# A change to a kernel

A Trainium2 kernel in Tile for eight cores. Each change is traced through the code before it is run; then its result is given, and at the end why.

## The inputs

From the reference program:

~~~python
D_MODEL = 1024
BATCH = 1
SEQ = 2048
DEPTH = 1
CHUNK = 64
HEAD_DIM = 64
EPS = 1e-6
SWA_Q_HEADS = 8
SWA_KV_HEADS = 2
SWA_GROUP = SWA_Q_HEADS // SWA_KV_HEADS
WINDOW = 128
WINDOW_CHUNKS = WINDOW // CHUNK
SB_HEADS = 8
SB_BLOCK = 128
NUM_BUCKETS = 32
MAX_DISTANCE = 128
N_GROUPS = 4
EXPERTS_PER_GROUP = 8
N_EXPERTS = N_GROUPS * EXPERTS_PER_GROUP
TOP_K = 2
D_EXPERT = 512
ROW_BLOCK = 128
A_Q_WIDTH = SWA_Q_HEADS * HEAD_DIM
A_KV_WIDTH = SWA_KV_HEADS * HEAD_DIM
B_WIDTH = SB_HEADS * HEAD_DIM
N_BRANCH = 2
IN_WIDTHS = [A_Q_WIDTH, A_KV_WIDTH, A_KV_WIDTH, B_WIDTH, B_WIDTH, B_WIDTH, N_BRANCH * D_MODEL]
IN_WIDTH = sum(IN_WIDTHS)
IN_SPLITS = [int(v) for v in np.cumsum(IN_WIDTHS)[:-1]]
kernel_name = "hybrid_swa_stickbreak_hmoe_block"
_drawn_inputs = setup_float32
def setup_float32(seed: int = 0) -> dict:
    key = jax.random.key(0)
    ks = jax.random.split(key, 20)
    f32 = jnp.float32
    nrm = lambda k, shape, scale: jax.random.normal(k, shape, f32) * scale
    return {
        "x": nrm(ks[0], (BATCH, SEQ, D_MODEL), 1.0),
        "norm_mix_g": 1.0 + nrm(ks[1], (DEPTH, D_MODEL), 0.02),
        "w_in": nrm(ks[2], (DEPTH, D_MODEL, IN_WIDTH), D_MODEL ** -0.5),
        "b_gate": nrm(ks[3], (DEPTH, N_BRANCH * D_MODEL), 0.02),
        "qa_norm_g": 1.0 + nrm(ks[4], (DEPTH, HEAD_DIM), 0.02),
        "ka_norm_g": 1.0 + nrm(ks[5], (DEPTH, HEAD_DIM), 0.02),
        "sinks": nrm(ks[6], (DEPTH, SWA_Q_HEADS), 0.5),
        "rel_bias_table": nrm(ks[7], (NUM_BUCKETS, SWA_Q_HEADS), 0.1),
        "w_proj_a": nrm(ks[8], (DEPTH, A_Q_WIDTH, D_MODEL), A_Q_WIDTH ** -0.5),
        "w_proj_b": nrm(ks[9], (DEPTH, B_WIDTH, D_MODEL), B_WIDTH ** -0.5),
        "w_out": nrm(ks[10], (DEPTH, D_MODEL, D_MODEL), D_MODEL ** -0.5),
        "norm_ffn_g": 1.0 + nrm(ks[11], (DEPTH, D_MODEL), 0.02),
        "w_group": nrm(ks[12], (DEPTH, D_MODEL, N_GROUPS), D_MODEL ** -0.5),
        "b_group": nrm(ks[13], (DEPTH, N_GROUPS), 0.01),
        "w_router": nrm(ks[14], (DEPTH, D_MODEL, N_EXPERTS), D_MODEL ** -0.5),
        "b_router": nrm(ks[15], (DEPTH, N_GROUPS, EXPERTS_PER_GROUP), 0.01),
        "w1": nrm(ks[16], (DEPTH, N_EXPERTS, D_MODEL, D_EXPERT), D_MODEL ** -0.5),
        "w3": nrm(ks[17], (DEPTH, N_EXPERTS, D_MODEL, D_EXPERT), D_MODEL ** -0.5),
        "w2": nrm(ks[18], (DEPTH, N_EXPERTS, D_EXPERT, D_MODEL), D_EXPERT ** -0.5),
    }
def setup_float32(seed=0):
    import zlib
    import numpy as np
    out = dict(_drawn_inputs(seed))
    spreads = {}
    factors = {'b_gate': 5.142,
     'qa_norm_g': 8.0,
     'ka_norm_g': 7.195,
     'sinks': 8.0,
     'rel_bias_table': 3.117,
     'b_group': 14.067,
     'b_router': 4.218}
    for name, (base, spread) in spreads.items():
        noise = np.random.default_rng([zlib.crc32(name.encode()), seed]).standard_normal(out[name].shape)
        drawn = base * np.exp(spread * noise) if base else spread * noise
        out[name] = __import__('jax').numpy.asarray(drawn.astype(out[name].dtype))
    for name, factor in factors.items():
        out[name] = (out[name] * factor).astype(out[name].dtype)
    return out
def setup_inputs():
    return {k: jnp.asarray(v).astype(jnp.bfloat16) for k, v in setup_float32(0).items()}
~~~

## The kernel

This version passes the check below. Parts that the changes do not touch are left out, as marked.

~~~python
import math
import ml_dtypes
import numpy as np
import concourse.bass as bass
import concourse.tile as tile
from concourse import mybir
from concourse.kernels.custom_comms.operand import get_peer_info
from concourse.libnrt import ArmIdentity
BF = mybir.dt.bfloat16
F32 = mybir.dt.float32
F32R = mybir.dt.float32r
ACT = mybir.ActivationFunctionType
ALU = mybir.AluOpType
AX = mybir.AxisListType
GROUPS = [list(range(8))]
CAP = 32
PHYS = {ArmIdentity(k, n=128).logical: k for k in range(128)}
NEG = -30000.0
EPS = 1e-6
def input_shard_spec() -> dict[str, tuple]:
    eight = ("core_a", "core_b", "hbm")
    return {
        "rel_bias_table": (None, eight),
        "sinks": (None, eight),
    }
def _bucket_onehot():
    rel = np.arange(320) - 191
    n = np.abs(rel)
    nf = np.maximum(n, 1).astype(np.float32)
    large = 8 + (np.log(nf / np.float32(8)) / np.float32(math.log(16.0)) * np.float32(8)).astype(np.int32)
    large = np.minimum(large, 15)
    b = np.where(rel > 0, 16, 0) + np.where(n < 8, n, large)
    return (np.arange(32)[:, None] == b[None, :]).astype(np.float32)
def _consts():
# ... lines 35 to 46 left out
    iota = np.tile(np.arange(32, dtype=np.float32), (128, 1))
# ... lines 48 to 53 left out
    arr = np.concatenate([ident, negtri, negm, tris, ones, band, band0, iota, strip, lom, (i + j == 127), np.tile(np.arange(1, 17), (128, 1)), 2.0 * ident], axis=1)
# ... lines 55 to 63 left out
def kernel(tc: tile.TileContext, ins: dict, outs: list) -> None:
# ... lines 65 to 71 left out
    bscr = nc.dram_tensor("bscr", [1, 320], BF)
    V = nc.vector
    with (
        tc.sbuf_pool(name="const", bufs=1) as cp,
        tc.sbuf_pool(name="slab", bufs=1) as sl,
        tc.psum_pool(name="big", bufs=3) as pb,
        tc.psum_pool(name="acc", bufs=2) as pa,
    ):
        ET = mybir.EngineType
        order = tc.manual_schedule(engines={ET.PE, ET.Activation, ET.Pool, ET.SP, ET.DVE})
        order.__enter__()
        def big():
            return pb.tile([128, 1024], F32, tag="big", name="big")
        def acc():
            return pa.tile([128, 512], F32, tag="acc", name="acc")
        def accb():
            return pa.tile([128, 1024], BF, tag="acc", name="accb")
        def tmp(tag, shape, dt, bufs=1):
            return sl.tile(shape, dt, name=tag, tag=tag, bufs=bufs)
        pid = nc.sync.partition_id()
        pid_a = nc.scalar.partition_id()
        x_own = cp.tile([128, 2, 1024], BF, name="x_own")
        xv = ins["x"][0, :, :].rearrange("(c o i) d -> c o i d", c=4, o=8)
        for c in range(4):
            eng, pp = (nc.sync, pid) if c % 2 == 0 else (nc.scalar, pid_a)
            eng.dma_start(
                out=x_own[(c % 2) * 64:(c % 2) * 64 + 64, c // 2, :],
                in_=xv[c, bass.ds(pp, 1), :, :].rearrange("o i d -> (o i) d"),
            )
        NCON = carr.shape[1]
        con = cp.tile([128, NCON], BF, name="con")
        nc.gpsimd.dma_start(out=con[:, 0:128], in_=ctab[:, 0:128])
        gT = cp.tile([128, 8], BF, name="gT")
# ... lines 105 to 117 left out
        wch = sl.tile([128, 4096], BF, name="wch", tag="F2")[:, 0:3072].rearrange("p (k n) -> p k n", k=8)
        wct = sl.tile([128, 4096], BF, name="wc", tag="F1")
        wc = wct[:, 0:2560].rearrange("p (k n) -> p k n", k=8)
        wkr = wct[:, 2560:3584].rearrange("p (k n) -> p k n", k=8)
        wkb = sl.tile([128, 4096], BF, name="wkb", tag="C1")
# ... lines 123 to 126 left out
        kqb = sl.tile([128, 4096], BF, name="kqb", tag="K")
        kbx = kqb[:, 0:2048]
        qbx = kqb[:, 2048:4096]
        def load_wc(n):
            nc.sync.dma_start(out=wc[:, :, n * 64:(n + 1) * 64], in_=wv[:, :, bass.ds(offs[n], 64)])
        def hold(ap):
            V.memset(ap, 0.0)
# ... lines 134 to 139 left out
        hs = cp.tile([128, 1], BF, name="hs")
        gqk = cp.tile([128, 2], BF, name="gqk")
        mhalf = cp.tile([128, 8], F32, name="mhalf")
        V.memset(mhalf[:], -0.5)
        warm = cp.tile([128, 1], F32, name="warm")
        nc.scalar.activation(warm[:], mhalf[:, 0:1], ACT.Square)
        def rstd_of(dst, ss, n, nf=1):
            V.tensor_scalar(dst, ss, 1.0 / n, EPS, ALU.mult, ALU.add)
            nc.gpsimd.tensor_tensor(dst, dst, mhalf[:, 0:nf], ALU.pow)
        identf = cp.tile([128, 128], F32, name="identf")
        V.tensor_copy(identf[:], ident)
        xT = cp.tile([128, 2, 8, 128], BF, name="xT", tag="h2")
        rbo = cp.tile([128, 4, 64], F32, name="rbo")
        rs2 = cp.tile([128, 2], F32, name="rs2")
        onesf = cp.tile([128, 128], F32, name="onesf")
        V.memset(onesf[:], 1.0)
        o64 = cp.tile([64, 1], F32, name="o64")
        V.memset(o64[:], 1.0 / 64)
        gTf = cp.tile([128, 8], F32, name="gTf")
# ... lines 159 to 169 left out
        def own_rstd():
# ... lines 171 to 175 left out
            nc.gpsimd.tensor_tensor(rs2[:], rs2[:], mhalf[:, 0:2], ALU.pow)
            ps = acc()
            for j in range(2):
                dg = tmp("dg", [128, 128], F32, 2)
# ... lines 180 to 182 left out
        h01 = sl.tile([128, 2, 8, 512], BF, name="h01", tag="B01")
        h23 = sl.tile([128, 2, 8, 512], BF, name="h23", tag="B23")
        hall = [h01[:, 0], h01[:, 1], h23[:, 0], h23[:, 1]]
        rba = sl.tile([64, 4, 512], F32, name="rba", tag="F0")
        def mid_loads():
            nc.gpsimd.dma_start(out=kbx[64:128, 512:2048], in_=stab[:, 512:2048])
            nc.gpsimd.dma_start(out=wkr, in_=wv[:, :, 512:640])
            nc.gpsimd.dma_start(out=con[:, 384:1056], in_=ctab[:, 384:1056])
            nc.gpsimd.dma_start(out=con[:, 1120:NCON], in_=ctab[:, 1120:NCON])
            nc.gpsimd.memset(qbx[64:128, :], 0.0)
        with tc.collective(replica_groups=GROUPS, shared_outs=[h01[:], h23[:], rba[:]], sems=5) as cc:
            for c in (0, 4, 1, 2, 3):
                if c < 4:
# ... lines 196 to 202 left out
                    if c == 1:
                        mid_loads()
                else:
                    inc = cc.remote_dma_broadcast_einops(
                        rba[:], rbo[0:64],
# ... lines 208 to 213 left out
        tbl = cp.tile([32, 1], BF, name="tbl")
        nc.sync.dma_start(out=tbl[:], in_=ins["rel_bias_table"][:, :])
        ohs = cp.tile([32, 320], BF, name="ohs")
        nc.sync.dma_start(out=ohs[:], in_=otab[:, :])
        snk = cp.tile([128, 1], BF, name="snk")
        nc.sync.dma_start(out=snk[:], in_=ins["sinks"][:, :].to_broadcast([128, 1]))
        bg = cp.tile([128, 16], BF, name="bg")
        rb = cp.tile([128, 36], BF, name="rb")
        wr = cp.tile([128, 8, 36], BF, name="wr")
        def late_loads():
            nc.sync.dma_start(out=bg[:], in_=ins["b_gate"][0:1, :].rearrange("o (t p) -> p (o t)", p=128))
            nc.sync.dma_start(out=rb[:, 0:4], in_=ins["b_group"][0:1, :].to_broadcast([128, 4]))
            nc.sync.dma_start(out=rb[:, 4:36], in_=ins["b_router"][0:1, :, :].rearrange("o g e -> o (g e)").to_broadcast([128, 32]))
            nc.sync.dma_start(out=wr[:, :, 0:4], in_=ins["w_group"][0, :, :].rearrange("(k p) n -> p k n", p=128))
            nc.sync.dma_start(out=wr[:, :, 4:36], in_=ins["w_router"][0, :, :].rearrange("(k p) n -> p k n", p=128))
        wqf = sl.tile([128, 8, 64], F32, name="wqf", tag="qk")
        gTb = gTf[:].unsqueeze(2).to_broadcast([128, 8, 128])
        V.tensor_tensor(wch[:, :, 256:384], wc[:, :, 0:128], gTb, ALU.mult)
        for k in range(8):
            nc.scalar.activation(wqf[:, k, :], wc[:, k, 128:192], ACT.Copy, scale=gTf[:, k:k + 1])
        V.tensor_copy(wch[:, :, 0:64], wqf[:])
        V.tensor_tensor(wch[:, :, 192:256], wqf[:], wch[:, :, 0:64], ALU.subtract)
        for k in range(8):
            nc.scalar.activation(
                wch[:, k, 64:192].rearrange("p (v h l) -> p v h l", v=2, h=4),
                wc[:, k, 192:320].rearrange("p (v l h) -> p v h l", v=2, h=4), ACT.Copy, scale=gTf[:, k:k + 1])
        wkf = wkb[:, 2048:4096].bitcast(F32).rearrange("p (k n) -> p k n", k=8)
        def own_kw():
            nc.gpsimd.tensor_tensor(wkf, wkr, gTb, ALU.mult)
        def own_kw2():
            V.tensor_copy(wkh[:, :, 0:128], wkf)
            V.tensor_tensor(wkh[:, :, 128:256], wkf, wkh[:, :, 0:128], ALU.subtract)
        gq8 = cp.tile([128, 2], F32, name="gq8")
        snkf = cp.tile([128, 1], F32, name="snkf")
        lom = cp.tile([128, 1], F32, name="lom")
        def small_consts():
            V.tensor_copy(gq8[:, 1:2], gqk[:, 1:2])
            V.scalar_tensor_tensor(gq8[:, 0:1], gqk[:, 0:1], 0.125, hs[:], ALU.mult, ALU.mult)
            V.tensor_copy(snkf[:], snk[:])
        bias = cp.tile([128, 192], F32, name="bias")
        bias0 = cp.tile([128, 192], F32, name="bias0")
        brow = cp.tile([1, 320], BF, name="brow", tag="brow")
        brev = cp.tile([128, 192], BF, name="brev", tag="brow2")
        def bias_row():
            psb = acc()
            nc.tensor.matmul(psb[0:1, 0:320], tbl[:], ohs[:], start=True, stop=True)
            V.tensor_copy(brow[:], psb[0:1, 0:320])
            nc.sync.dma_start(out=bscr[:, :], in_=brow[:])
            nc.sync.dma_start(out=brev[:], in_=bass.AP(bscr, 0, [[1, 128], [1, 192]]))
        def bias_tile():
            psb2 = acc()
            nc.tensor.matmul(psb2[:, 0:192], flip, brev[:], start=True, stop=True)
            V.tensor_tensor(bias0[:], psb2[:, 0:192], band0, ALU.add)
            V.tensor_tensor(bias[:], psb2[:, 0:192], band, ALU.add)
        vvh = sl.tile([128, 4096], BF, name="vvh", tag="VH")
        vv = vvh[:, 0:2048].rearrange("p (t n) -> p t n", t=16)
        hT = vvh[:, 2048:4096].rearrange("p (c k i) -> p c k i", c=4, k=8)
        def own_h(ks):
            for k in ks:
                V.scalar_tensor_tensor(
                    hT[:, :, k, :].rearrange("p (j c) i -> p j c i", j=2),
                    xT[:, :, k, :].rearrange("p j (c i) -> p j c i", c=2), gTf[:, k:k + 1],
                    rbo[:].rearrange("p (j c) i -> p j c i", j=2), ALU.mult, ALU.mult)
        qaT = sl.tile([128, 2048], F32, name="qaT", tag="Q0")
        kaT = sl.tile([128, 2112], F32, name="kaT", tag="Q1")
        V.memset(kaT[:, 0:64], 0.0)
        s01 = sl.tile([128, 4608], BF, name="s01", tag="S01")
        s2t = sl.tile([128, 5376], BF, name="s2t", tag="S2")
        sp = [s01[:, 0:1280], s01[:, 1280:4608], s2t[:], None]
        DIAG = {0: 0, 1: 512, 3: 896, 2: 1024}
        last = [None]
        psAs = {}
        def sp_block(c, j):
            dd = j - 4 * c
            if dd < 0:
                return sp[c][:, j * 512:(j + 1) * 512], 0
            o = c * 2048 + DIAG[dd]
            return sp[c][:, o:o + 512 - 128 * dd], 128 * dd
        def qkv_b(c):
            cs = slice(c * 512, (c + 1) * 512)
            psB = acc()
            for k in range(8):
                nc.tensor.matmul(psB[:], wch[:, k, 256:384], hall[c][:, k, :], start=(k == 0), stop=(k == 7))
            V.scalar_tensor_tensor(qbx[0:64, cs], psB[0:64, :], 0.125, rba[:, c, :], ALU.mult, ALU.mult)
            V.tensor_tensor(kbx[0:64, cs], psB[64:128, :], rba[:, c, :], ALU.mult)
        def qkv_a(c, q):
            if q == 0:
                psAs[c] = big()
            psA = psAs[c]
            for k in range(8):
                nc.tensor.matmul(
                    psA[:, q * 256:(q + 1) * 256], hall[c][:, k, q * 128:(q + 1) * 128], wch[:, k, 0:256],
                    start=(k == 0), stop=(k == 7),
                )
        qks = {}
        r16 = cp.tile([128, 16], F32, name="r16")
        def qkv_norm(c):
            psA = psAs[c]
            if c == 0:
                psr4 = acc()
                for q in range(16):
                    nc.tensor.matmul(psr4[:, q:q + 1], rba[:, q // 4, (q % 4) * 128:(q % 4 + 1) * 128], o64[:], start=True, stop=True)
                V.tensor_copy(r16[:], psr4[:, 0:16])
            r4 = r16[:, 4 * c:4 * c + 4]
            psAv = psA[:].rearrange("p (q n) -> p q n", q=4)
            V.tensor_tensor(vv[:, 4 * c:4 * c + 4, :], psAv[:, :, 64:192], r4.unsqueeze(2).to_broadcast([128, 4, 128]), ALU.mult)
            qf = tmp("ya", [128, 4, 64], F32, 2)
            V.tensor_copy(qf[:], psAv[:, :, 0:64])
            V.tensor_tensor(qf[:], qf[:], psAv[:, :, 192:256], ALU.add)
            sq = tmp("sq", [128, 4, 128], F32)[:, :, 0:64]
            V.tensor_tensor(sq, qf[:], qf[:], ALU.mult)
            s4 = tmp("s4", [128, 4], F32, 2)
            V.tensor_reduce(s4[:], sq, AX.X, ALU.add)
            V.tensor_tensor(s4[:], s4[:], r4, ALU.mult)
            V.tensor_tensor(s4[:], s4[:], r4, ALU.mult)
            rstd_of(s4[:], s4[:], 64, 4)
            qks[c] = (qf, s4, r4)
        def qkv_norm2(c):
            qf, s4, r4 = qks[c]
            V.tensor_tensor(s4[:], s4[:], r4, ALU.mult)
            qk = tmp("qk", [128, 4, 2, 64], F32)
            V.tensor_tensor(qk[:], qf[:].unsqueeze(2).to_broadcast([128, 4, 2, 64]), s4[:].unsqueeze(2).unsqueeze(3).to_broadcast([128, 4, 2, 64]), ALU.mult)
            qks[c] = qk
        def qkv_t(c):
            cs = slice(c * 512, (c + 1) * 512)
            psT = acc()
            for q in range(4):
                nc.tensor.transpose(psT[:, q * 128:(q + 1) * 128].bitcast(F32R), qks[c][:, q, :, :].rearrange("p a d -> p (a d)").bitcast(F32R), identf[:].bitcast(F32R))
            V.tensor_scalar(qaT[:, cs], psT[:], gq8[:, 0:1], None, ALU.mult)
        kao = tmp("ya", [128, 4, 64], F32, 2)
        kfs = {}
        def own_k(j):
            ps = acc()
            for k in range(8):
                nc.tensor.matmul(ps[:, 0:256], xT[:, j, k, :], wkh[:, k, :], start=(k == 0), stop=(k == 7))
            kf = tmp("yb", [128, 2, 64], F32, 2)
            V.tensor_copy(kf[:].rearrange("p a d -> p (a d)"), ps[:, 0:128])
            V.tensor_tensor(kf[:].rearrange("p a d -> p (a d)"), kf[:].rearrange("p a d -> p (a d)"), ps[:, 128:256], ALU.add)
            GP = nc.gpsimd
            GP.tensor_tensor(kf[:], kf[:], rs2[:, j:j + 1].unsqueeze(2).to_broadcast([128, 2, 64]), ALU.mult)
            k2 = tmp("dg", [128, 2, 64], F32, 2)
            GP.tensor_tensor(k2[:], kf[:], kf[:], ALU.mult)
            kfs[j] = (kf, k2)
        def own_k2(j):
            kf, k2 = kfs[j]
            sk = tmp("sk", [128, 2], F32, 2)
            V.tensor_reduce(sk[:], k2[:], AX.X, ALU.add)
            rstd_of(sk[:], sk[:], 64, 2)
            nc.gpsimd.tensor_tensor(kf[:], kf[:], sk[:].unsqueeze(2).to_broadcast([128, 2, 64]), ALU.mult)
            kfs[j] = kf
        def own_kt():
            psT = acc()
            for j in range(2):
                nc.tensor.transpose(psT[:, j * 128:(j + 1) * 128], kfs[j][:].rearrange("p a d -> p (a d)"), identf[:])
            V.tensor_scalar(kao[:].rearrange("p c i -> p (c i)"), psT[:, 0:256], gq8[:, 1:2], None, ALU.mult)
            kav = kaT[:, 64:2112].rearrange("p (c n) -> p c n", c=4)
            with tc.collective(replica_groups=GROUPS, shared_outs=[kaT[:]], sems=1) as cc:
                inc = cc.remote_dma_broadcast_einops(
                    kav, kao[:], remote_sem=cc.sems[0], repeat="R p c i -> S p c (R i)")
                cc.wait_inc(cc.sems[0], inc, acquire=[kav])
        def z_pair(c, jp):
            cs = slice(c * 512, (c + 1) * 512)
            z = big()
            for d in range(2):
                nc.tensor.matmul(z[:, d * 512:(d + 1) * 512], kbx[:, (jp + d) * 128:(jp + d + 1) * 128], qbx[:, cs], start=True, stop=True)
            last[0] = nc.scalar.activation(sp[c][:, jp * 512:(jp + 2) * 512], z[:], ACT.Softplus)
        def z_diag(c):
            z = big()
            z2 = acc()
            for d in range(4):
                w = 512 - 128 * d
                dst = z2[:, 0:256] if d == 2 else z[:, DIAG[d]:DIAG[d] + w]
                nc.tensor.matmul(dst[:, 0:128], ident, negm, start=True, stop=False, skip_group_check=True)
                nc.tensor.matmul(dst, kbx[:, (4 * c + d) * 128:(4 * c + d + 1) * 128], qbx[:, c * 512 + d * 128:(c + 1) * 512], start=False, stop=True, skip_group_check=True)
            nc.scalar.activation(sp[c][:, c * 2048:c * 2048 + 1024], z[:], ACT.Softplus)
            last[0] = nc.scalar.activation(sp[c][:, c * 2048 + 1024:c * 2048 + 1280], z2[:, 0:256], ACT.Softplus)
        zb = cp.tile([128, 32], BF, name="zb")
        V.memset(zb[:], 0.0)
        def colsum(c):
            cs = slice(c * 512, (c + 1) * 512)
            S = acc()
            for g in range(2):
                o0 = 64 + 32 * g
                nc.tensor.matmul(S[o0:o0 + 32, :], zb[:], xT[:, 0, 0:4, :], start=True, stop=False, skip_group_check=True)
            nb = 4 * c + 4
            for j in range(nb):
                spj, lo = sp_block(c, j)
                o0 = 64 + 32 * (j % 2)
                i = j // 2
                nc.tensor.matmul(S[o0:o0 + 32, lo:512], strip[:, 15 - i:47 - i], spj, start=False, stop=(j >= nb - 2), skip_group_check=True)
            if c == 0:
                V.tensor_copy(lom[:], lomb[:, 0:1])
            hi = tmp("hi", [128, 512], BF)
            V.tensor_copy(hi[64:128, :], S[64:128, :])
            V.scalar_tensor_tensor(qbx[64:128, cs], hi[64:128, :], lom[64:128, :], S[64:128, :], ALU.mult, ALU.add)
        wgs = []
        def load_wg(g):
            wg = sl.tile([128, 8, 512], BF, name=f"wg{g}", tag=f"C{g % 2}")
            if g == 0:
                hold(wg[0:1, 0, 0:1])
            nc.sync.dma_start(out=wg[:], in_=wv[:, :, 2304 + g * 512:2304 + (g + 1) * 512])
            wgs.append(wg)
        es = {}
        ss_ = {}
        def swa_scores(c):
            psS = big()
            for q in range(4):
                t = 4 * c + q
                nc.tensor.matmul(psS[:, q * 256:q * 256 + 192], qaT[:, t * 128:(t + 1) * 128].bitcast(F32R), kaT[:, t * 128:t * 128 + 192].bitcast(F32R), start=True, stop=True)
            s = tmp("s", [128, 4, 192], F32, 2)
            psSv = psS[:].rearrange("p (q n) -> p q n", q=4)[:, :, 0:192]
            if c == 0:
                V.tensor_tensor(s[:, 0, :], psSv[:, 0, :], bias0[:], ALU.add)
                V.tensor_tensor(s[:, 1:4, :], psSv[:, 1:4, :], bias[:].unsqueeze(1).to_broadcast([128, 3, 192]), ALU.add)
            else:
                V.tensor_tensor(s[:], psSv, bias[:].unsqueeze(1).to_broadcast([128, 4, 192]), ALU.add)
            m = tmp("m", [128, 4], F32, 2)
            V.tensor_reduce(m[:], s[:], AX.X, ALU.max)
            V.tensor_scalar(m[:], m[:], snkf[:], -1.0, ALU.max, ALU.mult)
            ss_[c] = (s, m)
        def swa_exp(c):
            s, m = ss_[c]
            den = tmp("den", [128, 5], F32, 2)
            e = tmp("e", [128, 4, 256], BF, 2)
            for q in range(4):
                i = nc.scalar.activation(e[:, q, 64:256], s[:, q, :], ACT.Exp, bias=m[:, q:q + 1], accum_out=den[:, q:q + 1])
            i = nc.scalar.activation(m[:], m[:], ACT.Exp, bias=snkf[:])
            ss_[c] = (e, m, den)
        def swa_nrm(c):
            e, m, den = ss_[c]
            V.tensor_tensor(den[:, 0:4], den[:, 0:4], m[:], ALU.add)
            V.reciprocal(den[:, 0:4], den[:, 0:4])
            for q in range(4):
                V.tensor_scalar(e[:, q, 64:256], e[:, q, 64:256], den[:, q:q + 1], None, ALU.mult)
            es[c] = e
        def alloc_sp3():
            sp[3] = sl.tile([128, 7424], BF, name="sp3", tag="B01")[:]
        zq = {c: [lambda c=c, jp=jp: z_pair(c, jp) for jp in range(0, 4 * c, 2)] + [lambda c=c: z_diag(c)] for c in range(4)}
        A = lambda c, q: (lambda: qkv_a(c, q))
        items = [
            (lambda: qkv_b(0), None), (lambda: qkv_a(0, 0), 0), (lambda: qkv_a(0, 1), None),
            (lambda: (qkv_b(1), load_wg(0), late_loads()), None), (lambda: (qkv_a(0, 2), own_h((0, 1)), own_kw()), None),
            (lambda: (qkv_a(0, 3), own_h((2, 3)), qkv_norm(0)), None),
            (lambda: (qkv_a(1, 0), own_h((4, 5))), 1), (lambda: (qkv_a(1, 1), own_h((6, 7))), None), (lambda: (qkv_norm2(0), qkv_b(2), small_consts(), bias_row()), None),
            (lambda: (qkv_a(1, 2), own_kw2()), None), (lambda: qkv_t(0), None), (lambda: (qkv_a(1, 3), qkv_norm(1), alloc_sp3()), None),
            (lambda: qkv_b(3), 2), (lambda: (qkv_a(2, 0), own_k(0)), 3), (lambda: (qkv_a(2, 1), qkv_norm2(1)), None),
            (lambda: (qkv_a(2, 2), own_k(1), own_k2(0)), None), (lambda: qkv_t(1), None),
            (lambda: (qkv_a(2, 3), own_k2(1), qkv_norm(2)), None),
            (A(3, 0), None), (lambda: (qkv_a(3, 1), qkv_norm2(2)), None),
            (lambda: (qkv_a(3, 2), own_kt(), load_wg(1)), None), (lambda: qkv_t(2), None),
            (lambda: (qkv_a(3, 3), qkv_norm(3), bias_tile()), None),
            (lambda: swa_scores(0), None), (lambda: (qkv_norm2(3), swa_scores(1)), None), (lambda: qkv_t(3), None),
        ]
        avail, done = [], []
        left = {}
        for fn, c in items:
            fn()
            if done and done[0][1] <= 0:
                colsum(done.pop(0)[0])
            done = [(d, n - 1) for d, n in done]
            if c is not None:
                avail += [(c, z) for z in zq[c]]
                left[c] = len(zq[c])
            elif avail:
                d, z = avail.pop(0)
                z()
                left[d] -= 1
                if left[d] == 0:
                    done.append((d, 1))
        while avail:
            d, z = avail.pop(0)
            z()
            left[d] -= 1
            if left[d] == 0:
                done.append((d, 1))
        late_sums = [d for d, n in done]
        wps = sl.tile([128, 2, 4, 1024], BF, name="wps", tag="B23")
        for b, nm in enumerate(("w_proj_a", "w_proj_b")):
            nc.sync.dma_start(out=wps[:, b], in_=ins[nm][0, :, :].rearrange("(p h) n -> p h n", h=4))
        wos = [sl.tile([128, 4, 1024], BF, name=f"wo{b}", tag=f"F{b}") for b in range(2)]
        wov = ins["w_out"][0, :, :].rearrange("(k p) n -> p k n", p=128)
        for b in range(2):
            nc.sync.dma_start(out=wos[b][:], in_=wov[:, 4 * b:4 * b + 4, :])
        yra = cp.tile([128, 4, 4, 64], BF, name="yra")
        yrb = cp.tile([128, 4, 4, 64], BF, name="yrb")
        for i in range(2):
            e = tmp("e", [128, 4, 256], BF, 2)
            V.memset(e[:, :, 0:64], 0.0)
        tgt = cp.tile([128, 2, 16, 128], BF, name="tg")
        bgf = cp.tile([128, 16], F32, name="bgf")
        V.tensor_scalar(bgf[:], bg[:], 0.5, None, ALU.mult)
        def gates(u):
            ps = acc()
            for f in range(2):
                ft = 2 * u + f
                for k in range(8):
                    nc.tensor.matmul(ps[:, f * 256:(f + 1) * 256], wgs[u // 2][:, k, (ft % 4) * 128:(ft % 4 + 1) * 128], hT[:, :, k, :], start=(k == 0), stop=(k == 7))
            st_ = tmp("sq" if u % 2 else "qk", [128, 512], F32)
            V.tensor_copy(st_[:], ps[:])
            for f in range(2):
                ft = 2 * u + f
                nc.scalar.activation(
                    tgt[:, :, ft, :], st_[:, f * 256:(f + 1) * 256].rearrange("p (j t) -> p j t", j=2),
                    ACT.Tanh, bias=bgf[:, ft:ft + 1], scale=0.5)
        def swa_out(c):
            e = es[c]
            psT = accb()
            for q in range(4):
                nc.tensor.transpose(psT[:, q * 256:q * 256 + 128], e[:, q, 0:128], ident)
                nc.tensor.transpose(psT[:, q * 256 + 128:q * 256 + 256], e[:, q, 128:256], ident)
            pT = tmp("pT", [128, 1024], BF, 2)
            V.tensor_copy(pT[:], psT[:])
            es[c] = pT
        def swa_av(c):
            pT = es[c]
            psY = acc()
            for q in range(4):
                t = 4 * c + q
                if t:
                    nc.tensor.matmul(psY[:, q * 128:(q + 1) * 128], vv[:, t - 1, :], pT[:, q * 256:q * 256 + 128], start=True, stop=False)
                nc.tensor.matmul(psY[:, q * 128:(q + 1) * 128], vv[:, t, :], pT[:, q * 256 + 128:q * 256 + 256], start=(t == 0), stop=True)
            ya = tmp("ya", [64, 512], BF, 2)
            V.tensor_copy(ya[:], psY[0:64, :])
            send(yra, ya[:], c, cc.sems[c])
        def sb_steps(c):
            cs0 = c * 512
            st = {}
            nfull = 4 * c
            def L_full(jp):
                L = big()
                for d in range(2):
                    j = jp + d
                    dst = L[:, d * 512:(d + 1) * 512]
                    nc.tensor.matmul(dst, kbx[:, j * 128:(j + 1) * 128], qbx[:, cs0:cs0 + 512], start=True, stop=False)
                    nc.tensor.matmul(dst, negtri, sp_block(c, j)[0], start=False, stop=True)
                aT = tmp("a", [128, 1024], BF, 4)
                i = nc.scalar.activation(aT[:], L[:], ACT.Exp)
                st[jp] = aT
            def L_diag():
                L = big()
                L2 = big()
                for d in range(4):
                    j = nfull + d
                    w = 512 - 128 * d
                    dst = L2[:, 0:256] if d == 2 else L[:, DIAG[d]:DIAG[d] + w]
                    nc.tensor.matmul(dst[:, 0:128], ident, negm, start=True, stop=False, skip_group_check=True)
                    nc.tensor.matmul(dst, kbx[:, j * 128:(j + 1) * 128], qbx[:, cs0 + 128 * d:cs0 + 512], start=False, stop=False, skip_group_check=True)
                    nc.tensor.matmul(dst, negtri, sp_block(c, j)[0], start=False, stop=True, skip_group_check=True)
                aT = tmp("a", [128, 1024], BF, 4)
                i = nc.scalar.activation(aT[:], L[:], ACT.Exp)
                aT2 = tmp("a", [128, 1024], BF, 4)
                i = nc.scalar.activation(aT2[:, 0:256], L2[:, 0:256], ACT.Exp)
                st["d"] = (aT, aT2)
            def AV_full(jp):
                if jp == 0:
                    st["Y"] = acc()
                for d in range(2):
                    nc.tensor.matmul(st["Y"][:], vv[:, jp + d, :], st[jp][:, d * 512:(d + 1) * 512], start=(jp + d == 0), stop=False, skip_group_check=True)
            def AV_diag():
                if c == 0:
                    st["Y"] = acc()
                aT, aT2 = st["d"]
                for d in range(4):
                    w = 512 - 128 * d
                    src = aT2[:, 0:256] if d == 2 else aT[:, DIAG[d]:DIAG[d] + w]
                    nc.tensor.matmul(st["Y"][:, 128 * d:512], vv[:, nfull + d, :], src, start=(c == 0 and d == 0), stop=(d == 3), skip_group_check=True)
                yb = tmp("yb", [64, 512], BF, 2)
                V.tensor_copy(yb[:], st["Y"][64:128, :])
                send(yrb, yb[:], c, cc.sems[4 + c])
            res = [(lambda jp=jp: L_full(jp), lambda jp=jp: AV_full(jp)) for jp in range(0, nfull, 2)]
            return res + [(L_diag, AV_diag)]
        gffn = cp.tile([128, 1024], BF, name="gffn", tag="gbc")
        nc.gpsimd.dma_start(out=gffn[:], in_=ins["norm_ffn_g"][0:1, :].to_broadcast([128, 1024]))
        h2 = cp.tile([128, 2, 1024], BF, name="h2", tag="h2")
        x2 = [tgt[:, j].rearrange("p f t -> p (f t)").bitcast(F32) for j in range(2)]
        P, PwT = [None, None], [None, None]
        rt = [None]
        def small(shape, nm, dt=F32):
            return cp.tile(shape, dt, name=nm)
        mgs = {}
        sss = {}
        def merge(j, hook=None):
            mg = tmp("mg", [128, 8, 128], BF)
            for f2 in range(2):
                ps = big()
                for b in range(2):
                    yr = (yra, yrb)[b]
                    for f in range(4):
                        for h in range(4):
# ... lines 603 to 606 left out
                            )
                t1 = tmp("sq", [128, 512], F32)
                t2 = tmp("qk", [128, 512], F32)
                V.scalar_tensor_tensor(t1[:], tgt[:, j, 4 * f2:4 * f2 + 4, :].rearrange("p f t -> p (f t)"), 1.0, ps[:, 0:512], ALU.add, ALU.mult)
                V.scalar_tensor_tensor(t2[:], tgt[:, j, 8 + 4 * f2:12 + 4 * f2, :].rearrange("p f t -> p (f t)"), 1.0, ps[:, 512:1024], ALU.add, ALU.mult)
                V.tensor_tensor(mg[:, 4 * f2:4 * f2 + 4, :].rearrange("p f t -> p (f t)"), t1[:], t2[:], ALU.add)
                if hook and f2 == 0:
# ... lines 614 to 616 left out
        def merge_out(j):
            mg = mgs[j]
            xg = tmp("junk", [128, 1024], BF)
            ss = tmp("ss", [128, 2], F32, 2)
            pss = [acc() for _ in range(2)]
            for kg in range(2):
                for half in range(2):
# ... lines 624 to 628 left out
            for half in range(2):
                hs_ = slice(half * 512, (half + 1) * 512)
                V.scalar_tensor_tensor(xg[:, hs_], pss[half][:], 0.5, gffn[:, hs_], ALU.mult, ALU.mult)
                nc.scalar.activation(h2[:, j, hs_], pss[half][:], ACT.Square, scale=0.5, accum_out=ss[:, half:half + 1])
                nc.scalar.activation(x2[j][:, hs_], pss[half][:], ACT.Copy, scale=0.5)
            sss[j] = ss
            xgs[j] = xg
        def merge_ss(j):
            ss = sss[j]
            V.scalar_tensor_tensor(ss[:, 0:1], ss[:, 0:1], 1024.0 * EPS, ss[:, 1:2], ALU.add, ALU.add)
            nc.gpsimd.tensor_tensor(ss[:, 0:1], ss[:, 0:1], mhalf[:, 0:1], ALU.pow)
        def merge_norm(j):
            nc.scalar.activation(h2[:, j, :], xgs[j][:], ACT.Copy, scale=sss[j][:, 0:1])
        lg = small([128, 2, 36], "lg")
        h2Tt = [None, None]
        def logits_t(j):
            psT = pb.tile([128, 2048], BF, tag="big", name="psT")
            for k in range(8):
                nc.tensor.transpose(psT[:, k * 128:(k + 1) * 128], xgs[j][:, k * 128:(k + 1) * 128], ident)
            h2Tt[j] = tmp("h2T", [128, 8, 128], BF)
            V.tensor_copy(h2Tt[j][:], psT[:, 0:1024].rearrange("p (k t) -> p k t", k=8))
        def logits(j):
            psl = acc()
            for k in range(8):
                nc.tensor.matmul(psl[:, 0:36], h2Tt[j][:, k, :], wr[:, k, :], start=(k == 0), stop=(k == 7))
            V.scalar_tensor_tensor(lg[:, j, :], psl[:, 0:36], sss[j][:, 0:1], rb[:], ALU.mult, ALU.add)
# ... lines 655 to 660 left out
        def route(j):
            V.tensor_reduce(gmx[:, j:j + 1], lg[:, j, 0:4], AX.X, ALU.max)
            goh = small([128, 4], f"goh{j}")
            V.tensor_scalar(goh[:], lg[:, j, 0:4], gmx[:, j:j + 1], 1e30, ALU.is_lt, ALU.mult)
            V.tensor_tensor(
                ems[:, j, :].rearrange("p (g e) -> p g e", g=4), lg[:, j, 4:36].rearrange("p (g e) -> p g e", g=4),
                goh[:].unsqueeze(2).to_broadcast([128, 4, 8]), ALU.subtract)
            V.max(m8[:, j, :], ems[:, j, :])
            V.tensor_scalar(Mt[:, j, :], ems[:, j, :], m8[:, j, 1:2], None, ALU.is_ge)
            V.tensor_scalar(offs_[:, j, :], Mt[:, j, :], -1000.0, 1000.0, ALU.mult, ALU.add)
        rks = [None, None]
        def route_b(j):
            psr = acc() if j else big()
            if j:
                nc.tensor.matmul(psr[:, 0:32], ones, Mt[:, 0, :], start=True, stop=False)
            nc.tensor.matmul(psr[:, 0:32], tris, Mt[:, j, :], start=(j == 0), stop=True)
            rk = small([128, 32], f"rk{j}", BF)
            rks[j] = rk
            V.tensor_tensor(rk[:], psr[:, 0:32], offs_[:, j, :], ALU.add)
            P[j] = tmp("e", [128, 32, 32], BF, 2)
        def route_p(j, h):
            rkv = rks[j][:].rearrange("p (c e) -> p c e", e=4)
            pv = P[j][:].rearrange("p (c e) s -> p c e s", e=4)
            io = iota32.unsqueeze(1).unsqueeze(1)
            V.tensor_tensor(
                pv[:, :, 2 * h:2 * h + 2, :], rkv[:, :, 2 * h:2 * h + 2].unsqueeze(3).to_broadcast([128, 8, 2, 32]),
                io.to_broadcast([128, 8, 2, 32]), ALU.is_equal)
        Pws = [None, None]
        wms = [None, None]
        def route_weights():
            for j in range(2):
                V.tensor_scalar(gd[:, j, :], lg[:, j, 0:4], gmx[:, j:j + 1], None, ALU.subtract)
            ge = small([128, 2, 4], "ge")
            nc.scalar.activation(ge[:], gd[:], ACT.Exp)
            dm = small([128, 2], "dm")
            V.tensor_tensor(dm[:], m8[:, :, 1], m8[:, :, 0], ALU.subtract)
            de = small([128, 2], "de")
            nc.scalar.activation(de[:], dm[:], ACT.Exp)
            gs = small([128, 2], "gs")
            V.tensor_reduce(gs[:], ge[:], AX.X, ALU.add)
            W1 = small([128, 2], "W1")
            V.tensor_scalar(W1[:], de[:], 1.0, None, ALU.add)
            V.tensor_tensor(W1[:], W1[:], gs[:], ALU.mult)
            V.reciprocal(W1[:], W1[:])
            W2 = small([128, 2], "W2")
            V.tensor_tensor(W2[:], W1[:], de[:], ALU.mult)
            W12 = small([128, 2], "W12")
            V.tensor_tensor(W12[:], W1[:], W2[:], ALU.subtract)
            for j in range(2):
                wm = small([128, 32], f"wm{j}")
                wms[j] = wm
                V.tensor_scalar(wm[:], ems[:, j, :], m8[:, j, 0:1], W12[:, j:j + 1], ALU.is_equal, ALU.mult)
                V.scalar_tensor_tensor(wm[:], Mt[:, j, :], W2[:, j:j + 1], wm[:], ALU.mult, ALU.add)
                Pws[j] = tmp("pT", [128, 4, 2, 8, 16], BF, 2)
                pv = P[j][:].rearrange("p (c e) (b s) -> p e b c s", e=4, b=2)
                wv_ = wm[:].rearrange("p (c e) -> p e c", e=4)
                for e in range(4):
                    for b in range(2):
                        nc.gpsimd.tensor_tensor(Pws[j][:, e, b], pv[:, e, b], wv_[:, e, :].unsqueeze(2).to_broadcast([128, 8, 16]), ALU.mult)
        def route_T(j):
            psT = accb()
            for a in range(8):
                nc.tensor.transpose(psT[:, a * 128:(a + 1) * 128], Pws[j][:, a // 2, a % 2].rearrange("p c s -> p (c s)"), ident)
            PwT[j] = tmp("s", [128, 8, 128], BF, 2)
            V.tensor_copy(PwT[j][:], psT[:].rearrange("p (a t) -> p a t", a=8))
        wx = {}
        def wslot(nm, tag, half=None):
            return sl.tile([128, 4096], BF, name=nm, tag=tag)[:]
        def load_w(dst, which, e):
            ee = pid * 4 + e
            kk = 4 if which == "w2" else 8
            v = dst.rearrange("p (k n) -> p k n", k=kk)
            nc.sync.dma_start(out=v, in_=ins[which][0, bass.ds(ee, 1), :, :].rearrange("o (k p) n -> p (o k) n", p=128))
            wx[(which, e)] = v
        with tc.collective(replica_groups=GROUPS, shared_outs=[yra[:], yrb[:]], sems=8) as cc:
            def send(dst, src, c, sem):
                inc = cc.remote_dma_broadcast_einops(
                    dst[:, :, c, :], src, remote_sem=sem,
                    rearrange="R (h l) (S i) -> S (R l) h i", sizes={"h": 4, "l": 16},
                )
                cc.wait_inc(sem, inc, acquire=[dst[:, :, c, :]])
            seq = []
            for c in range(4):
                seq += [(c, n, s) for n, s in enumerate(sb_steps(c))]
            G, X, N, T, O, S = gates, swa_exp, swa_nrm, swa_out, swa_av, swa_scores
            extra = {
                0: [(X, 0)] + [(colsum, d) for d in late_sums] + [(G, 0), (X, 1)], 1: [(N, 0), (G, 1)], 2: [(T, 0), (S, 2)], 3: [(O, 0), (N, 1), (X, 2)], 4: [(T, 1), (G, 2)],
                5: [(O, 1), (S, 3)], 6: [(N, 2), (G, 3)], 7: [(T, 2), (X, 3), (G, 4)], 8: [(O, 2), (G, 5)], 9: [(N, 3)],
                10: [(T, 3), (G, 6), (lambda _: V.tensor_scalar(gffn[:], gffn[:], 32.0, None, ALU.mult), 0)], 11: [(O, 3), (G, 7)], 13: [(merge, 0)],
            }
            pend = []
            for n, (c, _, (lf, av)) in enumerate(seq):
                lf()
                ex = list(extra.get(n, []))
                if ex:
                    fn, a = ex.pop(0)
                    fn(a)
                pend.append(av)
                if len(pend) > 2:
                    pend.pop(0)()
                for fn, a in ex:
                    fn(a)
                if n in (1, 6):
                    load_wg(2 + n // 6)
                if n == 10:
                    for w_, tg_ in (("w1", "F2"), ("w3", "Q0"), ("w2", "Q1")):
                        load_w(wslot("wx0" + w_, tg_), w_, 0)
                if n == 15:
                    load_w(wslot("wx3w1", "C0"), "w1", 3)
                    load_w(wslot("wx3w3", "C1"), "w3", 3)
            while pend:
                pend.pop(0)()
            merge_out(0)
            merge_ss(0)
        e1ab = sl.tile([128, 2, 4096], BF, name="e1ab", tag="B01")
        load_w(e1ab[:, 0], "w1", 1)
        load_w(e1ab[:, 1], "w3", 1)
        gps = {}
        def gather_mm(ps, h, d2, j):
            for d in range(2):
                dt_ = 2 * d2 + d
                nc.tensor.matmul(
                    ps[:, d * 512:(d + 1) * 512], h2[:, j, dt_ * 128:(dt_ + 1) * 128],
                    P[j][:].rearrange("p (c e) s -> p c e s", e=4)[:, :, 2 * h:2 * h + 2, :], start=(j == 0), stop=(j == 1))
        def pre_gather(d2):
            gps[(0, d2)] = big()
            gather_mm(gps[(0, d2)], 0, d2, 0)
        def warm_pe(n):
            d = big()
            for _ in range(n):
                nc.tensor.matmul(d[:, 0:512], ident, x_own[:, 0, 0:512], start=True, stop=True)
        merge_norm(0)
        logits_t(0)
        merge(1, lambda: logits(0))
        route(0)
        merge_out(1)
        route_b(0)
        route_p(0, 0)
        merge_ss(1)
        warm_pe(2)
        logits_t(1)
        warm_pe(4)
        logits(1)
        merge_norm(1)
        route(1)
        route_p(0, 1)
        warm_pe(3)
        pre_gather(0)
        route_b(1)
        pre_gather(1)
        pre_gather(2)
        route_p(1, 0)
        route_p(1, 1)
        e2ab = sl.tile([128, 2, 4096], BF, name="e2ab", tag="B23")
        load_w(e2ab[:, 0], "w1", 2)
        load_w(e2ab[:, 1], "w3", 2)
        load_w(wslot("wx1w2", "F0"), "w2", 1)
        load_w(wslot("wx2w2", "F1"), "w2", 2)
        xs = [sl.tile([128, 2, 8, 8, 32], BF, name=f"xs{i}", tag=("S01", "S2")[i]) for i in range(2)]
        xrt = [sl.tile([128, 2, 8, 8, 32], BF, name=f"xr{i}", tag=("K", "VH")[i]) for i in range(2)]
        xr = [xrt[e // 2][:, e % 2] for e in range(4)]
        with tc.collective(replica_groups=GROUPS, shared_outs=[t[:] for t in xrt], sems=4) as cc:
            for h in range(2):
                for d2 in range(4):
                    if (h, d2) in gps:
                        ps = gps[(h, d2)]
                    else:
                        ps = big()
                        gather_mm(ps, h, d2, 0)
                    gather_mm(ps, h, d2, 1)
                    src = ps[:].rearrange("p (k c e s) -> p e c k s", k=2, c=8, e=2)
                    for e in range(2):
                        if d2 % 2:
                            nc.scalar.activation(xs[h][:, e, :, 2 * d2:2 * d2 + 2, :], src[:, e], ACT.Copy)
                        else:
                            V.tensor_copy(xs[h][:, e, :, 2 * d2:2 * d2 + 2, :], src[:, e])
                for e in (2 * h, 2 * h + 1):
# ... lines 838 to 842 left out
        route_weights()
        psn = acc()
        for j in range(2):
            nc.tensor.matmul(psn[:, 0:32], ones, Mt[:, j, :], start=(j == 0), stop=(j == 1))
# ... lines 847 to 852 left out
        yr2 = [sl.tile([128, 2, 2, 2, 512], BF, name=f"yr2{i}", tag=("S01", "S2")[i]) for i in range(2)]
        ov = out[0, :, :].rearrange("(c r i) d -> c i r d", c=4, r=8)
        fin = []
        tk = cp.tile([1, 1], BF, name="tk")
        hts = {}
        def up(e):
            ht = tmp("a", [128, 4, 2, 128], BF, 4)
            w13 = (wx[("w1", e)], wx[("w3", e)])
            for f2 in range(2):
                ps = big()
                for b in range(2):
                    for f in range(2):
                        ft = 2 * f2 + f
                        for k in range(8):
                            nc.tensor.matmul(ps[:, b * 512 + f * 256:b * 512 + (f + 1) * 256], w13[b][:, k, ft * 128:(ft + 1) * 128], xr[e][:, :, k, :].rearrange("p r (b s) -> p b r s", b=2), start=(k == 0), stop=(k == 7))
                sg = tmp("hi", [128, 512], BF)
                nc.scalar.activation(sg[:], ps[:, 0:512], ACT.Silu)
                V.tensor_tensor(ht[:, 2 * f2:2 * f2 + 2, :, :].rearrange("p f b t -> p (f b t)"), sg[:], ps[:, 512:1024], ALU.mult)
            hts[e] = ht
        def blank(i):
            f = sl.tile([128, 8, 2, 512], BF, name=f"fin{i}", tag="B01" if i == 0 else "B23")
            fin.append(f)
# ... lines 875 to 883 left out
        with tc.collective(replica_groups=GROUPS, shared_outs=[t[:] for t in yr2] + [f[:] for f in fin], sems=12) as cc:
# ... lines 885 to 902 left out
            def spill(n):
# ... lines 904 to 911 left out
                V.tensor_tensor(pf[:], pf[:], full[:], ALU.mult)
                eq = tmp("sq", [128, 16, 32], F32)
                V.tensor_tensor(
                    eq[:], pf[:].unsqueeze(1).to_broadcast([128, 16, 32]),
                    slot1.unsqueeze(2).to_broadcast([128, 16, 32]), ALU.is_equal)
                pr = tmp("qk", [128, 16, 32], F32)
                sel_ = small([128, 3, 16], "selw")
                V.tensor_tensor(pr[:], eq[:], iota32.unsqueeze(1).to_broadcast([128, 16, 32]), ALU.mult)
# ... lines 920 to 937 left out
                ET_ = mybir.EngineType
                with tc.For_i(0, n, 1) as it:
                    ex = nc.values_load(eidx[0:1, bass.ds(it, 1)], engines=(ET_.SP,), min_val=0, max_val=31)
                    vs = []
                    for w_, dst in (("w1", w1s), ("w3", w3s), ("w2", w2s)):
                        kk = 4 if w_ == "w2" else 8
                        v = dst.rearrange("p (k n) -> p k n", k=kk)
                        nc.sync.dma_start(out=v, in_=ins[w_][0, bass.ds(ex, 1), :, :].rearrange("o (k p) n -> p (o k) n", p=128))
# ... lines 946 to 965 left out
            def combine(half, j, es_):
                if es_[0] == 0:
                    pcs[half, j] = acc()
                for e in es_:
                    for b in range(2):
                        nc.tensor.matmul(
                            pcs[half, j][:], PwT[j][:, 2 * e + b, :], yr2[e // 2][:, e % 2, half, b, :],
                            start=(e == 0 and b == 0), stop=(e == 3 and b == 1))
            def finish(half, j, of):
                V.tensor_tensor(of[:, j, :], pcs[half, j][:], x2[j][:, half * 512:(half + 1) * 512], ALU.add)
# ... lines 976 to 990 left out
            def store(half, j, us=(0, 1)):
                for arm in tc.SwitchCoreId([ET.SP], n=128):
                    if arm.logical % 8 == 0:
                        for u in us:
                            nc.sync.dma_start(
                                out=ov[2 * j + u][:, :, half * 512:(half + 1) * 512], in_=fin[half][u * 64:u * 64 + 64, :, j, :])
# ... lines 997 to 1000 left out
            def tick():
                nc.gpsimd.memset(tk[:], 0.0)
                nc.sync.dma_start(out=bscr[:, 0:1], in_=tk[:])
# ... lines 1004 to 1021 left out
~~~

## The check

Each version is built for the chip and then run in the instruction-level simulator with its race detector on. The run must end, and the outputs must be finite and agree with the reference within bounds. A version can fail by a data race, a semaphore race, a deadlock, NaN or inf, wrong values, a read of memory that it has not written, or a refusal by the build. The simulator fills memory that was never written with NaN and refuses most reads of bytes that still belong to an earlier tile. Tile gives a tile its slot at its first write; tiles of one tag take their slots in the order in which the code first writes them, while other ready work may be reordered; a deadlock over slots is found when the kernel is built.

## Change 1, to the kernel above

~~~diff
--- before.py
+++ after.py
@@ -446,6 +446,21 @@
             for q in range(4):
                 V.tensor_scalar(e[:, q, 64:256], e[:, q, 64:256], den[:, q:q + 1], None, ALU.mult)
             es[c] = e
+        tgt = cp.tile([128, 2, 16, 128], BF, name="tg")
+        bgf = cp.tile([128, 16], F32, name="bgf")
+        def gates(u):
+            ps = acc()
+            for f in range(2):
+                ft = 2 * u + f
+                for k in range(8):
+                    nc.tensor.matmul(ps[:, f * 256:(f + 1) * 256], wgs[u // 2][:, k, (ft % 4) * 128:(ft % 4 + 1) * 128], hT[:, :, k, :], start=(k == 0), stop=(k == 7))
+            st_ = tmp("sq" if u % 2 else "qk", [128, 512], F32)
+            V.tensor_copy(st_[:], ps[:])
+            for f in range(2):
+                ft = 2 * u + f
+                nc.scalar.activation(
+                    tgt[:, :, ft, :], st_[:, f * 256:(f + 1) * 256].rearrange("p (j t) -> p j t", j=2),
+                    ACT.Tanh, bias=bgf[:, ft:ft + 1], scale=0.5)
         def alloc_sp3():
             sp[3] = sl.tile([128, 7424], BF, name="sp3", tag="B01")[:]
         zq = {c: [lambda c=c, jp=jp: z_pair(c, jp) for jp in range(0, 4 * c, 2)] + [lambda c=c: z_diag(c)] for c in range(4)}
@@ -461,8 +476,8 @@
             (lambda: (qkv_a(2, 3), own_k2(1), qkv_norm(2)), None),
             (A(3, 0), None), (lambda: (qkv_a(3, 1), qkv_norm2(2)), None),
             (lambda: (qkv_a(3, 2), own_kt(), load_wg(1)), None), (lambda: qkv_t(2), None),
-            (lambda: (qkv_a(3, 3), qkv_norm(3), bias_tile()), None),
-            (lambda: swa_scores(0), None), (lambda: (qkv_norm2(3), swa_scores(1)), None), (lambda: qkv_t(3), None),
+            (lambda: (qkv_a(3, 3), qkv_norm(3), bias_tile(), V.tensor_scalar(bgf[:], bg[:], 0.5, None, ALU.mult)), None),
+            (lambda: (gates(1), qkv_norm2(3), swa_scores(0)), None), (lambda: qkv_t(3), None), (lambda: swa_scores(1), None),
         ]
         avail, done = [], []
         left = {}
@@ -499,22 +514,6 @@
         for i in range(2):
             e = tmp("e", [128, 4, 256], BF, 2)
             V.memset(e[:, :, 0:64], 0.0)
-        tgt = cp.tile([128, 2, 16, 128], BF, name="tg")
-        bgf = cp.tile([128, 16], F32, name="bgf")
-        V.tensor_scalar(bgf[:], bg[:], 0.5, None, ALU.mult)
-        def gates(u):
-            ps = acc()
-            for f in range(2):
-                ft = 2 * u + f
-                for k in range(8):
-                    nc.tensor.matmul(ps[:, f * 256:(f + 1) * 256], wgs[u // 2][:, k, (ft % 4) * 128:(ft % 4 + 1) * 128], hT[:, :, k, :], start=(k == 0), stop=(k == 7))
-            st_ = tmp("sq" if u % 2 else "qk", [128, 512], F32)
-            V.tensor_copy(st_[:], ps[:])
-            for f in range(2):
-                ft = 2 * u + f
-                nc.scalar.activation(
-                    tgt[:, :, ft, :], st_[:, f * 256:(f + 1) * 256].rearrange("p (j t) -> p j t", j=2),
-                    ACT.Tanh, bias=bgf[:, ft:ft + 1], scale=0.5)
         def swa_out(c):
             e = es[c]
             psT = accb()
@@ -744,7 +743,7 @@
                 seq += [(c, n, s) for n, s in enumerate(sb_steps(c))]
             G, X, N, T, O, S = gates, swa_exp, swa_nrm, swa_out, swa_av, swa_scores
             extra = {
-                0: [(X, 0)] + [(colsum, d) for d in late_sums] + [(G, 0), (X, 1)], 1: [(N, 0), (G, 1)], 2: [(T, 0), (S, 2)], 3: [(O, 0), (N, 1), (X, 2)], 4: [(T, 1), (G, 2)],
+                0: [(X, 0)] + [(colsum, d) for d in late_sums] + [(G, 0), (X, 1)], 1: [(N, 0)], 2: [(T, 0), (S, 2)], 3: [(O, 0), (N, 1), (X, 2)], 4: [(T, 1), (G, 2)],
                 5: [(O, 1), (S, 3)], 6: [(N, 2), (G, 3)], 7: [(T, 2), (X, 3), (G, 4)], 8: [(O, 2), (G, 5)], 9: [(N, 3)],
                 10: [(T, 3), (G, 6), (lambda _: V.tensor_scalar(gffn[:], gffn[:], 32.0, None, ALU.mult), 0)], 11: [(O, 3), (G, 7)], 13: [(merge, 0)],
             }
~~~

### Trace

1. The hunks in order.
 - Hunk 1 moves `tgt`, `bgf` and `def gates(u)` above `alloc_sp3`, text unchanged. `gates` touches one "acc" PSUM slot, tag "sq" or "qk", `wgs`, `hT`, `bgf` and `tgt`.
 - Hunk 2 puts the `bgf` scaling at the end of the `qkv_norm(3)` item. It inserts `gates(1)` ahead of `qkv_norm2(3)`, puts `swa_scores(0)` after that, and swaps `qkv_t(3)` ahead of `swa_scores(1)`.
 - Hunk 3 deletes the old definitions and the old scaling.
 - Hunk 4 drops `(G, 1)` from step 1 of `extra`.

2. Are all eight gate blocks still computed once? `gates(1)` covers ft 2 and 3 in `items`. `extra` keeps G for 0, 2, 3, 4, 5, 6 and 7, giving ft 0, 1 and 4 to 15. All sixteen columns of `tgt` are written once, and `merge` is reached only at n=13.

3. Is `bgf` written before the new Tanh reads it? The tuple of item 22 evaluates `V.tensor_scalar(bgf[:], bg[:], 0.5, ...)`, and `gates(1)` is in item 23. `bg` is filled by the first DMA of `late_loads()` in item 3. Writer, scaler and reader stand in that order under the same tile names, so Tile makes the DMA wait and the DVE-to-ACT wait.

4. Are the matmul operands present? u=1 gives `wgs[0]`, columns 256:384 and 384:512. `load_wg(0)` runs in item 3 and appends that entry. `hT` needs all k: `own_h((0, 1))`, `((2, 3))`, `((4, 5))`, `((6, 7))` run in items 4 to 7. `vv` lies in columns 0:2048 of `vvh` and `hT` in 2048:4096, so the writes of `qkv_norm(3)` do not land in `hT`.

5. Can C0 be overwritten too early? `load_wg(2)` at n=1 writes tag C0. The readers of wg0 are now `gates(1)` in item 23 and `gates(0)` at n=0, both written earlier; the slot is released after both. wg1 in C1 is read by G 2 and G 3 and is not altered.

6. Tag "sq", one buffer of 2048 bytes: `qkv_norm(3)` writes a [128,4,128] F32 tile and its last reader is `V.tensor_reduce(s4[:], sq, ...)` in item 22. `gates(1)` then takes the slot with [128,512] F32, the same 2048 bytes. Its readers are the two Tanh calls. The next "sq" user written is `gates(3)`. No reader of the old tile comes later.

7. Tag "qk": does the order hold? `qkv_norm2(3)` writes it in item 23 and `qkv_t(3)` reads it in item 24. The next writer is `gates(0)`, in the collective at n=0. `gates(1)` takes "sq", so it does not come between the two. `s4` and `r4` of chunk 3 are still held in `qks[3]` from `qkv_norm(3)`.

8. PSUM slots: does `gates(1)` hang on "acc"? Two slots exist. `bias_tile` fills `psb2` and reads it on DVE in the same item. `gates(1)` allocates one slot and frees it by `V.tensor_copy(st_[:], ps[:])`. A following `z_diag` or `colsum` allocates one and drains it inline. `psAs[3]` was last read in item 22, so the "big" ring gets its slot back. The two groups at columns 0:256 and 256:512 share a bank, but the first is complete before the second starts; clearing bits leaves its data, as the Trainium skill's PSUM page says.

9. Does the item loop still hand out the same score blocks? There are 26 items before and after, and the last three all carry None. zq holds 1+3+5+7 = 16 blocks, popped at the same places, so `late_sums` is the same list.

10. `swa_scores(0)` reads `qaT` columns 0:512 (item 10), `kaT` (acquired in item 20) and `bias0` (item 22). `swa_scores(1)` reads `qaT` 512:1024 from item 16; `qkv_t(3)` writes 1536:2048. Tags "s" and "m" take chunks 0, 1 in the old order. The swap changes no value.

11. New operands: Tanh reads SBUF F32 with a [128,1] F32 bias and writes SBUF BF16, the same form as the remaining gates. A Tanh among the Softplus calls may cost a table load, which the compiler places before the activation. `tgt` and `bgf` keep their own sizes and names in the one-buffer const pool, so no space is added.

12. `_consts`, `merge` and `merge_out` are partly unseen; the change needs no line there. The riskiest new access is the Tanh bias read of `bgf`, closed by the scaling in item 22 after `late_loads()` in item 3. Per-engine order follows one program order, and with the slot checks of steps 5 to 8 no cycle is found. The forecast is a pass.

Verdict before the run: it passes the check (chance of passing: 90 in 100).

### Result

The version passed the check.

## Why change 1 passed

A near version read memory that it had not written, or went out of bounds:

~~~text
concourse.bass_interp.WorkerFailure: Worker process crashed during simulation: 1 (exit code 1), 3 (exit code 1), 5 (exit code 1), 6 (exit code 1), 7 (exit code 1), 8 (exit code 1)
Worker 1 raised RuntimeError: Attempt to read data for sbuf tensor bg_218 (id: 35) accessed memory that's uninitialized
(The other workers' errors are in this exception's `raised`, and on stderr.)
~~~

From that version to this one:

~~~diff
--- before.py
+++ after.py
@@ -449,5 +449,4 @@
         tgt = cp.tile([128, 2, 16, 128], BF, name="tg")
         bgf = cp.tile([128, 16], F32, name="bgf")
-        V.tensor_scalar(bgf[:], bg[:], 0.5, None, ALU.mult)
         def gates(u):
             ps = acc()
@@ -478,6 +477,6 @@
             (A(3, 0), None), (lambda: (qkv_a(3, 1), qkv_norm2(2)), None),
             (lambda: (qkv_a(3, 2), own_kt(), load_wg(1)), None), (lambda: qkv_t(2), None),
-            (lambda: (qkv_a(3, 3), qkv_norm(3), bias_tile()), None),
-            (lambda: (qkv_norm2(3), swa_scores(0)), None), (lambda: (gates(1), qkv_t(3)), None), (lambda: swa_scores(1), None),
+            (lambda: (qkv_a(3, 3), qkv_norm(3), bias_tile(), V.tensor_scalar(bgf[:], bg[:], 0.5, None, ALU.mult)), None),
+            (lambda: (gates(1), qkv_norm2(3), swa_scores(0)), None), (lambda: qkv_t(3), None), (lambda: swa_scores(1), None),
         ]
         avail, done = [], []
~~~

The likeliest break was the half-scaled gate bias. `gates(1)` now runs inside `items`, so its Tanh reads `bgf` there, and `bgf` comes from `V.tensor_scalar(bgf[:], bg[:], 0.5, None, ALU.mult)`. The only printed writer of `bg` is the first DMA in `late_loads()`, a function that runs only when the fourth entry of `items` is called. This version puts the scaling in the entry with `qkv_norm(3)` and `bias_tile()`, long after that call, and `gates(1)` in the next entry. Tile derives waits from accesses in the order traced, so the DMA precedes the scaling and the scaling precedes the Tanh.

The near version left the scaling beside the moved `bgf` allocation, where Python executes it before any entry of `items`. Nothing had been written to `bg` then, so no dependency existed; the simulator stopped with `bg_218` "uninitialized". The message names the tensor, and the scaling is its only printed reader. The other differing lines only place `gates(1)`.

The rule is the message's (here, the read of the unwritten `bg` is refused) together with the code's call order. The remaining inputs hold: `load_wg(0)` and all four `own_h` calls precede `gates(1)`, and `(G, 1)` is gone from `extra`, so each gate block is computed once.

On a chip. No chip run of this version is shown, and a pass in the simulator leaves that open.

The trace in hindsight. Step 3 decided it: it named `late_loads()` as the writer of `bg`, the scaling, then the Tanh, in that order, which is what the near version lacked. Step 12 picked the `bgf` read as the riskiest access; what broke the near version was the read before it, the scaling's read of `bg`.

Step 11's "no space is added" stands, since `tgt` and `bgf` keep their sizes and names. Recounted: 26 entries, 16 score blocks, 2048 bytes for "sq", columns 256:512 for ft 2 and 3, all correct. 

The pass settles the slot doubts of steps 5 to 8, since a deadlock over slots is found when the kernel is built. Step 12 named left-out functions without resting on them.

To carry over. When code that sat after deferred loads is moved earlier, find the call, not the definition, that writes each input, and check that every moved statement is traced after it; a bare statement among function definitions runs at once.
